# Scheduling and slot use of the activation sums for the seven-product gate projections

A Trainium2 kernel in Tile, reviewed for correctness before it was run.

## The reference

~~~python
import jax, jax.numpy as jnp
from jax import lax
import numpy as np
D_MODEL = 2048
BATCH = 1
SEQ = 256
DEPTH = 1
MEM_LEN = 256
RMS_EPS = 1e-6
MLSTM_HEADS = 4
MLSTM_WIDTH = D_MODEL // 2
MLSTM_V_DIM = MLSTM_WIDTH // MLSTM_HEADS
MLSTM_QK_DIM = MLSTM_V_DIM // 2
MLSTM_QK_WIDTH = MLSTM_HEADS * MLSTM_QK_DIM
MLSTM_CHUNK = 64
GATE_SOFTCAP = 15.0
RWKV_WIDTH = D_MODEL // 2
RWKV_HEAD = 64
RWKV_HEADS = RWKV_WIDTH // RWKV_HEAD
RWKV_DECAY_RANK = 64
RWKV_A_RANK = 64
RWKV_GATE_RANK = 160
RWKV_GN_EPS = 64e-5
MLSTM_COLS = (MLSTM_QK_WIDTH, MLSTM_QK_WIDTH, MLSTM_WIDTH, MLSTM_WIDTH, MLSTM_HEADS, MLSTM_HEADS)
RWKV_COLS = (RWKV_WIDTH, RWKV_WIDTH, RWKV_WIDTH, RWKV_DECAY_RANK, RWKV_A_RANK, RWKV_GATE_RANK)
MLSTM_TOTAL = sum(MLSTM_COLS)
RWKV_TOTAL = sum(RWKV_COLS)
GATE_TOTAL = 2 * D_MODEL
IN_COLS = MLSTM_TOTAL + RWKV_TOTAL + GATE_TOTAL
XATTN_HEADS = 4
XATTN_HEAD_DIM = 128
XATTN_WIDTH = XATTN_HEADS * XATTN_HEAD_DIM
D_FF = 4 * D_MODEL
CONV_WIDTH = 3
kernel_name = "hybrid_mlstm_rwkv7_gated_xattn_convffn"
def rms_norm(x, g):
    xf = x.astype(jnp.float32)
    y = xf * lax.rsqrt(jnp.mean(xf * xf, axis=-1, keepdims=True) + RMS_EPS)
    return (y * g).astype(x.dtype)
def split_cols(t, sizes):
    idx = [int(i) for i in np.cumsum(sizes)[:-1]]
    return jnp.split(t, idx, axis=-1)
def shift_right(t, n):
    return jnp.pad(t, ((0, 0), (n, 0), (0, 0)))[:, : t.shape[1]]
def softcap(t, cap):
    return cap * jnp.tanh(t / cap)
def mlstm_chunkwise(q, k, v, ig, logf):
    B, S, H, dk = q.shape
    dv = v.shape[-1]
    L = MLSTM_CHUNK
    NC = S // L
    def to_chunks(t):
        return t.reshape(B, NC, L, H, t.shape[-1]).transpose(1, 0, 3, 2, 4)
    def gate_chunks(t):
        return t.reshape(B, NC, L, H).transpose(1, 0, 3, 2)
    causal = jnp.tril(jnp.ones((L, L), dtype=bool))
    def body(carry, inp):
        C, n, m = carry
        qc, kc, vc, ic, fc = inp
        b = jnp.cumsum(fc, axis=-1)
        dmat = jnp.where(causal, b[..., :, None] - b[..., None, :] + ic[..., None, :], -jnp.inf)
        inter = b + m[..., None]
        m_t = jnp.maximum(inter, jnp.max(dmat, axis=-1))
        dexp = jnp.exp(dmat - m_t[..., None])
        w_inter = jnp.exp(inter - m_t)
        s = jnp.einsum('bhtd,bhsd->bhts', qc, kc) * dexp
        num = w_inter[..., None] * jnp.einsum('bhvd,bhtd->bhtv', C, qc) + jnp.einsum('bhts,bhsv->bhtv', s, vc)
        den = w_inter * jnp.einsum('bhd,bhtd->bht', n, qc) + jnp.sum(s, axis=-1)
        h = num / jnp.maximum(jnp.abs(den), jnp.exp(-m_t))[..., None]
        bL = b[..., -1]
        gs = bL[..., None] - b + ic
        m_new = jnp.maximum(bL + m, jnp.max(gs, axis=-1))
        carry_w = jnp.exp(bL + m - m_new)
        ws = jnp.exp(gs - m_new[..., None])
        C = carry_w[..., None, None] * C + jnp.einsum('bhs,bhsv,bhsd->bhvd', ws, vc, kc)
        n = carry_w[..., None] * n + jnp.einsum('bhs,bhsd->bhd', ws, kc)
        return (C, n, m_new), h
    init = (jnp.zeros((B, H, dv, dk), jnp.float32), jnp.zeros((B, H, dk), jnp.float32), jnp.zeros((B, H), jnp.float32))
    _, h = lax.scan(body, init, (to_chunks(q), to_chunks(k), to_chunks(v), gate_chunks(ig), gate_chunks(logf)))
    return h.transpose(1, 0, 3, 2, 4).reshape(B, S, H, dv)
def rwkv7_scan(r, w, k, v, kk, kka):
    B, S, H, N = r.shape
    def step(state, inp):
        rt, wt, kt, vt, kkt, kat = inp
        state = (state * wt[:, :, None, :]
                 - jnp.einsum('bhvk,bhk->bhv', state, kkt)[..., None] * kat[:, :, None, :]
                 + vt[..., None] * kt[:, :, None, :])
        return state, jnp.einsum('bhvk,bhk->bhv', state, rt)
    seq_major = lambda t: t.transpose(1, 0, 2, 3)
    init = jnp.zeros((B, H, N, N), jnp.float32)
    _, y = lax.scan(step, init, tuple(seq_major(t) for t in (r, w, k, v, kk, kka)))
    return y.transpose(1, 0, 2, 3)
def hybrid_mixer(h, w_in, b_i, b_f, head_norm, mu, w0, w_up, a0, a_up, g_up, k_k, k_a, r_k, ln_g, ln_b,
                 w_branch_a, w_branch_b, w_out):
    B, S, _ = h.shape
    f32 = jnp.float32
    proj = h @ w_in
    mlstm_p, rwkv_p, gate_p = split_cols(proj, (MLSTM_TOTAL, RWKV_TOTAL, GATE_TOTAL))
    q, k, v, o, ir, fr = split_cols(mlstm_p, MLSTM_COLS)
    q = q.reshape(B, S, MLSTM_HEADS, MLSTM_QK_DIM).astype(f32)
    k = k.reshape(B, S, MLSTM_HEADS, MLSTM_QK_DIM).astype(f32) * (MLSTM_QK_DIM ** -0.5)
    v = v.reshape(B, S, MLSTM_HEADS, MLSTM_V_DIM).astype(f32)
    ig = softcap((ir + b_i).astype(f32), GATE_SOFTCAP)
    logf = jax.nn.log_sigmoid(softcap((fr + b_f).astype(f32), GATE_SOFTCAP))
    hm = mlstm_chunkwise(q, k, v, ig, logf)
    hm = hm * lax.rsqrt(jnp.mean(hm * hm, axis=-1, keepdims=True) + RMS_EPS) * head_norm.reshape(MLSTM_HEADS, MLSTM_V_DIM)
    ha = (jax.nn.sigmoid(o.astype(f32)) * hm.reshape(B, S, MLSTM_WIDTH)).astype(h.dtype)
    rp = rwkv_p + (shift_right(rwkv_p, 1) - rwkv_p) * mu
    r, kr, vr, wl, al, gl = split_cols(rp, RWKV_COLS)
    w_log = -jax.nn.softplus(-(w0 + jnp.tanh(wl) @ w_up)) - 0.5
    decay = jnp.exp(-jnp.exp(w_log.astype(f32)))
    a = jax.nn.sigmoid(a0 + al @ a_up)
    g = jax.nn.sigmoid(gl) @ g_up
    heads = lambda t: t.reshape(B, S, RWKV_HEADS, RWKV_HEAD).astype(f32)
    per_head = lambda p: p.reshape(RWKV_HEADS, RWKV_HEAD).astype(f32)
    kk = heads(kr * k_k)
    kk = kk / jnp.maximum(jnp.linalg.norm(kk, axis=-1, keepdims=True), 1e-12)
    a_h = heads(a)
    kr = heads(kr * (1.0 + (a - 1.0) * k_a))
    r_h, v_h = heads(r), heads(vr)
    y = rwkv7_scan(r_h, heads(decay), kr, v_h, kk, kk * a_h)
    mean = jnp.mean(y, axis=-1, keepdims=True)
    var = jnp.mean(jnp.square(y - mean), axis=-1, keepdims=True)
    y = (y - mean) * lax.rsqrt(var + RWKV_GN_EPS) * per_head(ln_g) + per_head(ln_b)
    y = y + jnp.sum(r_h * kr * r_k.astype(f32), axis=-1, keepdims=True) * v_h
    hb = (y.reshape(B, S, RWKV_WIDTH) * g).astype(h.dtype)
    g_a, g_b = split_cols(gate_p, (D_MODEL, D_MODEL))
    merged = jax.nn.sigmoid(g_a) * (ha @ w_branch_a) + jax.nn.sigmoid(g_b) * (hb @ w_branch_b)
    return merged @ w_out
def cross_attention(h, mem_n, wq, wkv, wo):
    B, S, _ = h.shape
    M = mem_n.shape[1]
    q = (h @ wq).reshape(B, S, XATTN_HEADS, XATTN_HEAD_DIM)
    k, v = split_cols(mem_n @ wkv, (XATTN_WIDTH, XATTN_WIDTH))
    k = k.reshape(B, M, XATTN_HEADS, XATTN_HEAD_DIM)
    v = v.reshape(B, M, XATTN_HEADS, XATTN_HEAD_DIM)
    scores = jnp.einsum('bshd,bmhd->bhsm', q, k).astype(jnp.float32) * (XATTN_HEAD_DIM ** -0.5)
    p = jax.nn.softmax(scores, axis=-1).astype(v.dtype)
    o = jnp.einsum('bhsm,bmhd->bshd', p, v).reshape(B, S, XATTN_WIDTH)
    return o @ wo
def conv_glu_ffn(h, w_up, conv_w, conv_b, w_down):
    u = h @ w_up
    uc = conv_b + sum(conv_w[j] * shift_right(u, CONV_WIDTH - 1 - j) for j in range(CONV_WIDTH))
    gate, up = split_cols(uc, (D_FF, D_FF))
    return (jax.nn.gelu(gate, approximate=True) * up) @ w_down
def setup_inputs(seed: int = 0) -> dict:
    key = jax.random.key(seed)
    ks = iter(jax.random.split(key, 40))
    nrm = lambda shape, scale: scale * jax.random.normal(next(ks), shape, jnp.float32)
    gain = lambda n: 1.0 + nrm((DEPTH, n), 0.05)
    Dp = DEPTH
    conv_w = nrm((Dp, CONV_WIDTH, 2 * D_FF), 0.2).at[:, CONV_WIDTH - 1].add(1.0)
    return {
        "x": nrm((BATCH, SEQ, D_MODEL), 1.0),
        "mem": nrm((BATCH, MEM_LEN, D_MODEL), 1.0),
        "mix_pre_norm": gain(D_MODEL),
        "w_in": nrm((Dp, D_MODEL, IN_COLS), D_MODEL ** -0.5),
        "mlstm_b_i": nrm((Dp, MLSTM_HEADS), 0.1),
        "mlstm_b_f": jnp.linspace(3.0, 6.0, MLSTM_HEADS)[None] + nrm((Dp, MLSTM_HEADS), 0.1),
        "mlstm_head_norm": gain(MLSTM_WIDTH),
        "rwkv_mu": jax.random.uniform(next(ks), (Dp, RWKV_TOTAL), jnp.float32),
        "rwkv_w0": (-6.5 + 5.0 * jnp.linspace(0.0, 1.0, RWKV_WIDTH) ** 0.85)[None] + nrm((Dp, RWKV_WIDTH), 0.1),
        "rwkv_w_up": nrm((Dp, RWKV_DECAY_RANK, RWKV_WIDTH), 0.5 * RWKV_DECAY_RANK ** -0.5),
        "rwkv_a0": nrm((Dp, RWKV_WIDTH), 0.1),
        "rwkv_a_up": nrm((Dp, RWKV_A_RANK, RWKV_WIDTH), RWKV_A_RANK ** -0.5),
        "rwkv_g_up": nrm((Dp, RWKV_GATE_RANK, RWKV_WIDTH), RWKV_GATE_RANK ** -0.5),
        "rwkv_k_k": 0.85 + nrm((Dp, RWKV_WIDTH), 0.05),
        "rwkv_k_a": 1.0 + nrm((Dp, RWKV_WIDTH), 0.05),
        "rwkv_r_k": nrm((Dp, RWKV_HEADS, RWKV_HEAD), 0.1),
        "rwkv_ln_g": gain(RWKV_WIDTH),
        "rwkv_ln_b": nrm((Dp, RWKV_WIDTH), 0.02),
        "w_branch_a": nrm((Dp, MLSTM_WIDTH, D_MODEL), MLSTM_WIDTH ** -0.5),
        "w_branch_b": nrm((Dp, RWKV_WIDTH, D_MODEL), RWKV_WIDTH ** -0.5),
        "w_mix_out": nrm((Dp, D_MODEL, D_MODEL), D_MODEL ** -0.5),
        "mix_post_norm": gain(D_MODEL),
        "xattn_pre_norm": gain(D_MODEL),
        "mem_norm": gain(D_MODEL),
        "xattn_wq": nrm((Dp, D_MODEL, XATTN_WIDTH), D_MODEL ** -0.5),
        "xattn_wkv": nrm((Dp, D_MODEL, 2 * XATTN_WIDTH), D_MODEL ** -0.5),
        "xattn_wo": nrm((Dp, XATTN_WIDTH, D_MODEL), XATTN_WIDTH ** -0.5),
        "xattn_post_norm": gain(D_MODEL),
        "ffn_pre_norm": gain(D_MODEL),
        "ffn_w_up": nrm((Dp, D_MODEL, 2 * D_FF), D_MODEL ** -0.5),
        "ffn_conv_w": conv_w,
        "ffn_conv_b": nrm((Dp, 2 * D_FF), 0.02),
        "ffn_w_down": nrm((Dp, D_FF, D_MODEL), D_FF ** -0.5),
        "ffn_post_norm": gain(D_MODEL),
    }
def reference(x, mem, mix_pre_norm, w_in, mlstm_b_i, mlstm_b_f, mlstm_head_norm, rwkv_mu, rwkv_w0, rwkv_w_up,
              rwkv_a0, rwkv_a_up, rwkv_g_up, rwkv_k_k, rwkv_k_a, rwkv_r_k, rwkv_ln_g, rwkv_ln_b, w_branch_a,
              w_branch_b, w_mix_out, mix_post_norm, xattn_pre_norm, mem_norm, xattn_wq, xattn_wkv, xattn_wo,
              xattn_post_norm, ffn_pre_norm, ffn_w_up, ffn_conv_w, ffn_conv_b, ffn_w_down, ffn_post_norm):
    for l in range(DEPTH):
        h = rms_norm(x, mix_pre_norm[l])
        y = hybrid_mixer(h, w_in[l], mlstm_b_i[l], mlstm_b_f[l], mlstm_head_norm[l], rwkv_mu[l], rwkv_w0[l],
                         rwkv_w_up[l], rwkv_a0[l], rwkv_a_up[l], rwkv_g_up[l], rwkv_k_k[l], rwkv_k_a[l],
                         rwkv_r_k[l], rwkv_ln_g[l], rwkv_ln_b[l], w_branch_a[l], w_branch_b[l], w_mix_out[l])
        x = x + rms_norm(y, mix_post_norm[l])
        h = rms_norm(x, xattn_pre_norm[l])
        m = rms_norm(mem, mem_norm[l])
        x = x + rms_norm(cross_attention(h, m, xattn_wq[l], xattn_wkv[l], xattn_wo[l]), xattn_post_norm[l])
        h = rms_norm(x, ffn_pre_norm[l])
        x = x + rms_norm(conv_glu_ffn(h, ffn_w_up[l], ffn_conv_w[l], ffn_conv_b[l], ffn_w_down[l]), ffn_post_norm[l])
    return x
_drawn_inputs = setup_inputs
def setup_inputs(seed=0):
    import zlib
    import numpy as np
    out = dict(_drawn_inputs(seed))
    spreads = {}
    factors = {'mlstm_b_i': 64.0,
     'rwkv_w_up': 3.209,
     'rwkv_k_k': 9.985,
     'rwkv_ln_b': 4.984,
     'ffn_conv_b': 4.148}
    for name, (base, spread) in spreads.items():
        noise = np.random.default_rng([zlib.crc32(name.encode()), seed]).standard_normal(out[name].shape)
        drawn = base * np.exp(spread * noise) if base else spread * noise
        out[name] = __import__('jax').numpy.asarray(drawn.astype(out[name].dtype))
    for name, factor in factors.items():
        out[name] = (out[name] * factor).astype(out[name].dtype)
    return out
~~~

## The kernel before

This version deadlocked:

~~~text
DeadlockException: Deadlock detected!
Tile sy_3860 (needed by I-3861, InstTensorTensor from kernel.py::53) is waiting for a slot of tag 'big' of pool 'mp' (bufs=2); all of that tag's slots are held by BK_1309, KR_1308.
Tile raw_3866 (needed by I-3867, InstDMACopy from kernel.py::432) is waiting for a slot of tag 'raw' (without tag= or offset=, a tile's tag is its name) of pool 'wp' (bufs=4); all of that tag's slots are held by raw_3743, raw_3775, raw_3793, raw_3837.
If the tiles on a line above must be live at the same time, raise bufs= for their tag or give some of them another tag.
  line 2061, in kernel: with tile.TileContext(nc) as tc:
~~~

Parts that the change does not touch are left out, as marked.

~~~python
import math
from contextlib import ExitStack
import numpy as np
import concourse.bass as bass
import concourse.tile as tile
from concourse import mybir
F32 = mybir.dt.float32
F32R = mybir.dt.float32r
AF = mybir.ActivationFunctionType
ALU = mybir.AluOpType
AX = mybir.AxisListType
P = 128
D = 2048
S = 256
KD = D // P
EPS = 1e-6
GN_EPS = 64e-5
CAP = 15.0
DECAY = -math.exp(-0.5)
DFF = 8192
NSM = 296
LEAD = 5
_COLS = [
# ... lines 24 to 27 left out
PC = {}
# ... lines 29 to 32 left out
NPAR = _o
_CC = [("id", 128), ("sm", 64), ("im", 64), ("bd", 64)]
CC = {}
# ... lines 36 to 39 left out
NCON = _o
# ... lines 41 to 54 left out
class Spread:
    RATE_D, RATE_A, CAP, DEBT = 790.0, 820.0, 1200.0, -700.0
# ... lines 57 to 61 left out
    def _piece(self, s):
# ... lines 63 to 65 left out
        except StopIteration:
            s["done"] = True
        self.cd -= self.dve.spent - d0
        self.ca -= self.act.spent - a0
        if s["done"]:
            for l in (self.bulk, self.back, self.chains):
                if s in l:
                    l.remove(s)
    def add(self, gen, chain=0, phase=0, back=False, ahead_of=None):
        s = {"gen": gen, "done": False, "gap": chain, "next": self.tick + phase}
        if ahead_of in self.back:
            self.back.insert(self.back.index(ahead_of), s)
        else:
            (self.chains if chain else self.back if back else self.bulk).append(s)
        return s
    def own(self, gen):
        return {"gen": gen, "done": False}
    def half(self, front=False):
        self.tick += 1
# ... lines 85 to 87 left out
        for s in self.bulk[:1] + self.back[:2]:
            if self.cd > 0 and self.ca > 0 and not s["done"]:
                had = self.cd, self.ca
                self._piece(s)
# ... lines 92 to 97 left out
    def until(self, s, ready):
        while not ready():
            self._piece(s)
    def patience(self, s, n):
        for _ in range(n):
            if s["done"]:
                break
            yield
        self.need(s)
    def need(self, s):
        while s and not s["done"]:
            if s in self.bulk:
                self._piece(self.bulk[0])
# ... lines 111 to 118 left out
def _layer(ctx, tc, nc, d, dbg):
# ... lines 120 to 122 left out
    cp = ctx.enter_context(tc.tile_pool(name="cp", bufs=1))
    wp = ctx.enter_context(tc.tile_pool(name="wp", bufs=4))
    mp = ctx.enter_context(tc.tile_pool(name="mp", bufs=1))
    pp = ctx.enter_context(tc.tile_pool(name="pp", bufs=4, space=bass.MemoryType.PSUM))
    dp = ctx.enter_context(tc.tile_pool(name="dp", bufs=1, space=bass.MemoryType.DRAM))
    def U(name, shape=None, dt=F32):
        return mp.tile(shape or [P, 8, S], dt, tag="U", bufs=7, name=name)
    def T2(name, shape=None, dt=F32):
        return mp.tile(shape or [P, 2, S], dt, tag="T2", bufs=6, name=name)
    def big(name, shape=None, dt=F32):
        return mp.tile(shape or [P, KD, S], dt, tag="big", bufs=2, name=name)
    def hT(name):
        return mp.tile([P, 2, KD, S], F32R, tag="hT", bufs=1, name=name)
    def C(name, tag, shape=None, dt=F32):
        return mp.tile(shape or [P, S], dt, tag=tag, bufs=1, name=name)
    def small(name, shape, bufs=2):
        return mp.tile(shape, F32, tag="sm_" + name, bufs=bufs, name=name)
    def acc(name, shape=None):
        return pp.tile(shape or [P, 512], F32, tag="acc", bufs=4, name=name)
    def aux(name, shape=None):
        return pp.tile(shape or [P, 512], F32, tag="aux", bufs=4, name=name)
# ... lines 144 to 149 left out
    par = cp.tile([P, NPAR], F32, name="par")
    con = cp.tile([P, NCON], F32, name="con")
# ... lines 152 to 158 left out
    ones = cp.tile([P, 1], F32, name="ones")
    pool.memset(ones, 1.0)
    mhalf = cp.tile([P, 16], F32, name="mhalf")
# ... lines 162 to 164 left out
    bones = cp.tile([P, P], F32R, name="bones")
# ... lines 166 to 173 left out
    om = cp.tile([P, 27], F32, name="om")
    oka = cp.tile([P, 8], F32, name="oka")
# ... lines 176 to 211 left out
    class Stat:
        def __init__(self, name, tag="ysb1", sq="au", home=None):
            self.name, self.tag, self.sq, self.home = name, tag, sq, home
            self.rc = cp.tile([P, 2], F32, name=name + "_c")
            self.n = 0
            self.done = False
        def start(self):
            self.acc = C(self.name, self.tag, [P, 2, S])
# ... lines 220 to 233 left out
        def last(self, src, tag, meanwhile):
# ... lines 235 to 241 left out
            self.root(q)
            self.done = True
        def root(self, q):
            self.rb = C(self.name + "_b", self.home, [P, S]) if self.home else \
                cp.tile([P, S], F32, tag="strb", bufs=1, name=self.name + "_b")
            act.activation(self.rb, q, AF.Ln, scale=1.0 / D, bias=epsc)
            act.activation(self.rb, self.rb, AF.Exp, scale=-0.5)
        def column(self):
# ... lines 250 to 254 left out
            rstd_of(self.rc, q, D)
            self.done = True
        def rows(self, n, m, front=True):
            self.fold()
            for _ in range(n):
                yield
            while front and not side.front:
                yield
            if not front:
                side.ahead()
            q = aux("st", [P, S])
            mm(q, ones.broadcast_to((P, P)), self.parts[0])
            self.root(q)
            for _ in range(m):
                yield
            self.done = True
        def row(self):
            q = aux("stb", [P, S])
# ... lines 273 to 275 left out
        def column_of_sums(self, n=1, m=1, front=False):
            self.fold()
            for _ in range(n):
                yield
            while front and not side.front:
                yield
            self.column()
            self.done = False
            for _ in range(m):
                yield
            self.done = True
        def finish(self, n=2, m=2):
            yield from self.column_of_sums(n - 1, m, True)
            self.rb = cp.tile([P, S], F32, tag="strb", bufs=1, name=self.name + "_b")
            dve.tensor_copy(self.rb, self.row())
            yield
    blocks = []
    def block(kind, srcs, xs, evac, before=None, cols=512, pool_=None, pre=None, bankwise=False, tail=0,
              two=False, wide=None, seven=None, half=None):
        blocks.append(dict(kind=kind, srcs=srcs, xs=xs, evac=evac, before=before, cols=cols,
                           pool=pool_ or acc, pre=pre, task=None, bankwise=bankwise, tail=tail, two=two, wide=wide is not None, xw=wide,
                           seven=seven, half=half))
        return blocks[-1]
    class Half:
        at = (0, 2, 4, 6)
        def __init__(self, blk):
            self.w = d["w_in"][blk]
            self.q = dp.tile([P, len(self.at), 1024], F32, name=f"h{blk}")
            self.new = True
        def srcs(self):
            out = []
            for c in range(self.w.shape[0]):
                out.append(self.w[c])
                if c in self.at:
                    out.append(self.q[:, self.at.index(c)].rearrange("p (k c) -> p k c", k=2))
            self.pairs = [c + self.at.index(c) for c in self.at]
            return out
        def make(self):
            s = self.w[self.at[0]:self.at[-1] + 1:2].rearrange("n p k c -> p n (k c)")
            q = self.q
            for j in range(2):
                sp.dma_start(q[:, :, j * 256:j * 256 + 256], s[:, :, 0:256])
            yield
            sp.dma_start(q[:, :, 512:], s[:, :, 512:])
            yield
            pool.dma_start(q[:, :, 0:512], s[:, :, 256:768], accum_op=ALU.add)
            yield
            pool.dma_start(q[:, :, 512:768], q[:, :, 0:256], accum_op=ALU.add)
            yield
            pool.dma_start(q[:, :, 768:], q[:, :, 512:768], accum_op=ALU.add)
            yield
        def products(self, banks, ci, k, first, w, t):
            n = self.at.index(k // 2)
            if self.new:
                self.more = [aux("more") for _ in range(2)]
            x = [v[:, k:k + 2].rearrange("p k (t s) -> p (k t) s", t=2) for v in (hh, hl)]
            sa = [M["sx"][:, n, j] for j in range(2)]
            old = [banks[g // 2][:, g % 2 * 256:g % 2 * 256 + 256] for g in range(4)]
            more = [self.more[g // 2][:, g % 2 * 256:g % 2 * 256 + 256] for g in range(4)]
            col = lambda v, g: [u[:, g // 2, g % 2 * 256:g % 2 * 256 + 256] for u in v]
            prods = [(old[1], x, 2, col(w, 3)), (more[0], x, 0, col(w, 1)),
                     (old[0], sa, 3, col(w, 2)), (more[1], sa, 2, col(t, 2)), (more[2], sa, 1, col(t, 0)),
                     (more[3], sa, 0, col(t, 1)), (old[3], x, 3, col(t, 3))]
            lead = [first, self.new, False, False, self.new, False, first]
            order = [(0, 0, 0), (0, 1, 0), (0, 0, 1), (1, 0, 0), (1, 1, 0), (1, 0, 1)]
            order += [(p, 0, j) for p in (2, 3, 4, 5) for j in range(2)] + [(p, 1, 0) for p in (2, 3, 4, 5)]
            order += [(6, 0, 0), (6, 1, 0), (6, 0, 1)]
            end = ci == self.pairs[-1]
            for p, i, j in order:
                o, v, f, u = prods[p]
                mm(o, v[i][:, f], turns(u[j]), start=lead[p] and i == j == 0,
                   stop=end and p in (1, 3, 4, 5) and (i if p > 1 else j) == 1)
            self.new = False
        def join(self, banks):
            more = [self.more[g // 2][:, g % 2 * 256:g % 2 * 256 + 256] for g in range(4)]
            s = mp.tile([P, 4, 256], F32, tag="au1", bufs=1, name="sj")
            act.copy(s[:, 1], more[0])
            dve.tensor_add(s[:, 3], s[:, 1], more[1])
            act.copy(s[:, 0], more[2])
            yield
            dve.tensor_sub(s[:, 0], s[:, 0], s[:, 3])
            dve.tensor_sub(s[:, 3], s[:, 3], more[3])
            dve.tensor_add(s[:, 2], s[:, 0], more[3])
            yield
            for t in range(2):
                v = banks[t].rearrange("p (k c) -> p k c", k=2)
                dve.tensor_add(v, v, s[:, t * 2:t * 2 + 2])
            yield
    def half_sums(at):
        M["sx"] = mx = big("sx", [P, 4, 2, 4, P], F32R)
        for n, c in enumerate(at):
            tmp = big("sy", [P, 2, 2, S]) if n == 0 else tmp
            x = tmp[:, 0].rearrange("p k (t s) -> p (k t) s", t=2)
            f = tmp[:, 1].rearrange("p k (t s) -> p (k t) s", t=2)
            k = c * 2
            dve.tensor_add(tmp[:, 0], hh[:, k:k + 2], hl[:, k:k + 2])
            yield
            dve.tensor_sub(f[:, 0:2], x[:, 1:2].broadcast_to((P, 2, P)), x[:, 0:4:3])
            dve.tensor_sub(f[:, 2], f[:, 1], x[:, 0])
            yield
            dve.tensor_add(f[:, 3], x[:, 2], f[:, 2])
            act.copy(mx[:, n, 0], f)
            yield
            dve.tensor_sub(mx[:, n, 1], f, mx[:, n, 0])
            yield
    class Feed:
        def __init__(self):
            a, g = blocks[0]["srcs"], blocks[1]["srcs"]
            self.src = a[:LEAD] + [c for p in zip(a[LEAD:], g) for c in p] + g[len(a) - LEAD:]
            self.src += [s for b in blocks[2:] for s in b["srcs"]]
            n, self.pairs, self.preps, self.jobs, self.halves = sum(len(b["srcs"]) for b in blocks[:2]), {}, [], [], []
            for b in blocks[2:]:
                if b["seven"]:
                    for k in b["seven"]["at"]:
                        self.pairs[n + k], self.pairs[n + k + 1] = 0, 1
                        last = self.preps[-1]["c"] if self.preps else 0
                        self.preps.append(dict(next=max(n + k - 4, last + 2, n + 6), c=n + k, gen=self.prepare(n + k, k), steps=0, loads=0))
                if b["half"]:
                    self.halves.append(b["half"].make())
                n += len(b["srcs"])
            self.down = n - 128
            self.sums = {p["c"]: self.weight_sums(p["c"]) for p in self.preps}
            d0 = self.down
            h = d0 - sum(len(b["half"].at) for b in blocks if b["half"])
            starts = [62, 77, h - 370, h - 355, h - 340] + list(range(d0 - 304, d0 + 60, 15))
            for p, e in zip(self.preps, starts):
                for at in (0, 4, 6, 7, 8, 10, 12):
                    self.jobs.append((e + at, self.sums[p["c"]][3]))
            for e, gens in enumerate(zip(*[[(g, m) for m in range(5)] for g in self.halves])):
                for j, (g, _) in enumerate(gens):
                    self.jobs.append((HALF_AT[e] + j, g))
            self.jobs.sort(key=lambda t: t[0])
            self.raw, self.st, self.nd, self.ns, self.nl, self.nop = {}, {}, 0, 0, 0, 0
        def dma(self, upto):
            while self.nd <= min(upto, len(self.src) - 1):
                s = self.src[self.nd]
                if self.nd in self.pairs:
                    self.nd += 1
                    continue
                if s.shape[-1] == NSM:
                    c = self.nop
                    self.nop += 1
                    r = op[c][:, :, S:]
                    if c == 0:
                        act.dma_start(ws0, d["w_s0"])
                        act.activation(mhalf[:, 0:1], mhalf[:, 0:1], AF.Copy)
                        act.dma_start(r[:, 1], s[:, 1])
                        for j in range(2):
                            sp.dma_start(xq[0][:, j], d["op"][0, :, j, 0:S])
                    elif c == 1:
                        sp.dma_start(op[1][:, 0], d["op"][1, :, 0])
                        act.dma_start(op[1][:, 1], d["op"][1, :, 1])
                    else:
                        sp.dma_start(op[c], d["op"][c])
                else:
                    r = wp.tile(list(s.shape), F32, tag="raw", bufs=4, name="raw")
                    sp.dma_start(r, s)
                self.raw[self.nd] = r
                self.nd += 1
        def staged(self, name, r):
            w = wp.tile([P, 1024], F32R, tag=name, bufs=5, name=name)
            k, c = r.shape[1:]
            return w[:, 0:k * c].rearrange("p (k c) -> p k c", k=k)
        def pieces(self, n, *v):
            return [[t[:, k] for t in v] for k in range(2)] if n == LEAD + 1 else [v]
        def hi(self, upto):
            while self.ns <= min(upto, len(self.src) - 1):
                self.dma(self.ns)
                r = self.raw[self.ns]
# ... lines 445 to 469 left out
        def weight_sums(self, c):
            a, b = self.src[c][:, 0], self.src[c + 1][:, 0]
            q, r = [dp.tile([P, 1024], F32, name=f"{n}{c}") for n in "qr"]
# ... lines 473 to 489 left out
        def make_sums(self, i):
            while self.jobs and self.jobs[0][0] <= i:
                next(self.jobs.pop(0)[1])
        def pair_loads(self, i):
            old = dict(c=-2, steps=4, loads=4)
            for p in self.preps:
                c = p["c"]
                q, f, g, _ = self.sums[c]
                while p["loads"] < 4 and old["loads"] == 4 and i >= max(c - 12, self.down + 2):
                    n = p["loads"]
                    if n < 2 and self.nl <= old["c"] + n or n > 1 and old["steps"] < (2, 4)[n - 2]:
# ... lines 501 to 519 left out
        def ahead_of_pairs(self, i):
            for p in self.preps:
                while p["next"] <= i and p["steps"] < 4:
                    p["next"] += 1
                    p["steps"] += 1
# ... lines 525 to 544 left out
        def lo(self, upto):
            self.hi(upto)
            while self.nl <= min(upto, len(self.src) - 1):
                r = self.raw.pop(self.nl)
                wl = self.staged("wl", r)
# ... lines 550 to 561 left out
    def seven_products(b, banks, ci, w0h, w0l, w1h, w1l):
        sv = b["seven"]
        new = "more" not in sv
        if new:
            sv["ready"]()
# ... lines 567 to 578 left out
        for n, ((o, x, w), i, j) in enumerate(order):
            mm(o, x[i], turns(w[j]), start=new and o in more and i == j == 0,
               stop=ci == sv["at"][-1] and o in more and (i if o is not more[0] else j) == 1)
            if n in (5, 11, 17):
                side.half()
# ... lines 584 to 595 left out
    def run():
# ... lines 597 to 602 left out
        def work(b):
# ... lines 604 to 616 left out
            if b["half"]:
                nk -= 2 * len(b["half"].at)
            k = 0
            nt = len(b["srcs"]) if b["bankwise"] else b["tail"]
# ... lines 621 to 623 left out
            for ci, s in enumerate(b["srcs"]):
                if skip:
                    skip = False
                    continue
                join = b["seven"] and ci - b["seven"]["at"][-1]
                second = b["two"] and ci % 2
                if second:
                    k -= s.shape[1]
                if b["pre"]:
                    b["pre"](ci, feed)
                pair = 1 if b["seven"] and ci in b["seven"]["at"] or b["half"] and ci in b["half"].pairs else 0
                feed.lo(i + 1 + pair)
                side.half(True)
# ... lines 637 to 654 left out
                if b["half"] and pair:
# ... lines 656 to 658 left out
                    continue
                if b["seven"] and ci in b["seven"]["at"]:
                    seven_products(b, banks, ci, wh, wl, *feed.st.pop(i + 1))
                    k, i, skip = k + 2, i + 2, True
                    yield
                    continue
                for kj in range(s.shape[1]):
# ... lines 666 to 673 left out
                    elif b["kind"] == "fm":
                        xh, xl = turns(xh), turns(xl)
                        for m in range(nm):
# ... lines 677 to 679 left out
                            mm(o, a, xh, start=(first and m % 2 == 0), stop=False)
                            if not (b["two"] and ci == 0):
                                mm(o, a, xl, start=False, stop=False)
                            mm(o, c, xh, start=False, stop=last)
# ... lines 684 to 699 left out
                    k += 1
                    if kj + 1 < s.shape[1] and (not b["wide"] or kj % 2):
                        side.half()
                i += 1
# ... lines 704 to 762 left out
    NX = S + NSM
    op = [big("op0", [P, 3, 2, NX]), big("op1", [P, 3, 2, NX])]
    op = [op[c // 3][:, c % 3] for c in range(6)] + [U(f"op{c}", [P, 2, NX]) for c in (6, 7)]
    xq = [o[:, :, 0:S] for o in op]
# ... lines 767 to 791 left out
    def pre_r0(ci, feed):
# ... lines 793 to 799 left out
        if ci == 4:
            sp.dma_start(up[64:128], d["a_up"])
    M, tasks = {}, {}
    flip = [0]
    def PR():
# ... lines 805 to 812 left out
    def sm_evac(ps):
# ... lines 814 to 832 left out
        R = [T2("rows") for _ in range(4)]
        M["rows"] = R
        tasks["gates"] = side.add(gates(), chain=1)
        act.copy(R[0][0:4, 0], q[1][0:4, 1])
        act.copy(R[0][0:4, 1], q[2][0:4, 0])
        act.activation(wa[0:64], wa[0:64], AF.Tanh)
        tasks["smr"] = side.add(sm_rest(wa, gl0, gl1), back=True)
        yield
    def sm_rest(wa, gl0, gl1):
# ... lines 842 to 853 left out
        for _ in range(6):
            yield
        for i, (name, bias) in enumerate((("lw", "w0"), ("at", "a0"))):
            o = M[name] = U(name)
            for p4 in range(2):
# ... lines 859 to 874 left out
    cols = cp.tile([P, 8, 4], F32, name="cols")
    enm = cp.tile([P, 2, 4], F32, name="enm")
    IS, YQ, YF = 6, 2, 2
    CI = {(0, 0): 0, (0, 1): 1, (0, 2): 2, (0, 3): 3, (1, 2): 4, (1, 3): 5}
    id4 = cp.tile([4, 4], F32R, name="id4")
    def gates():
        act.copy(id4, con[0:4, 0:4])
        RT = M["rows"]
        R = [RT[i // 2][0:4, i % 2] for i in range(8)]
# ... lines 884 to 975 left out
    pce = cp.tile([P, 8, 4], F32, name="pce")
# ... lines 977 to 989 left out
    def k_evac(hf):
        def gen(ps):
            if hf == 0:
                M["KR"] = big("KR", [P, 8, 4, 2, 64])
                M["BK"] = big("BK", [P, 8, 4, 2, 64])
            kr = M["BK"].rearrange("p a c s t -> p a (c s t)")
            for g in range(2):
# ... lines 997 to 1003 left out
            for g in range(2):
                tasks["k"] = side.add(k_group(hf * 4 + g * 2), back=True)
            if hf == 1:
                tasks["inv"] = side.add(inverses(), back=True)
        return gen
    def k_group(p0):
        yield from side.patience(tasks["smr"], 60)
        KR, BK, at, lw, rr = M["KR"], M["BK"], M["at"], M["lw"], M["rr"]
        ss = slice(p0, p0 + 2)
        yield from side.patience(tasks["gates"], 60)
        if p0 == 0:
            tables("natural_log_exp_and_others")
# ... lines 1016 to 1037 left out
        for j in range(2):
            act.activation(k2[:, j], at[:, p0 + j], AF.Identity, scale=pcol("ka", p0 + j), bias=oka[:, p0 + j:p0 + j + 1])
        dve.tensor_mul(kk, kk, nr)
        dve.tensor_mul(KR8[:, :, 1], f8(rr[:, ss]), f8(ep))
# ... lines 1042 to 1047 left out
        act.activation(nr, cum, AF.Exp, scale=-DECAY)
        dve.tensor_mul(kk, kk, at[:, ss])
        yield
        for e in range(2):
# ... lines 1052 to 1068 left out
    def inverses():
        yield from side.patience(tasks["k"], 60)
        KR, BK = M["KR"], M["BK"]
        flat = lambda v: v.rearrange("p a b -> p (a b)")
        L = C("L", "au0", [P, 32, 32])
# ... lines 1074 to 1089 left out
        A = C("A", "au1", [P, 32, 32])
        dve.transpose(flat(A), flat(comp))
        yield
        tmp = C("tmp", "bg0", [P, 1024])
        for j in range(31):
            n = j + 1, 31 - j
            o = tmp[:, 0:n[0] * n[1]].rearrange("p (r i) -> p r i", r=n[0])
            dve.tensor_tensor(o, L[:, 0:j + 1, j].unsqueeze(2).broadcast_to((P,) + n),
                              A[:, j, j + 1:32].unsqueeze(1).broadcast_to((P,) + n), op=ALU.mult)
# ... lines 1099 to 1112 left out
    def start_rwkv():
        if M.get("inv") and ("v", 0) in M and ("v", 1) in M and 0 not in tasks:
            tasks[0] = tasks[1] = side.add(together([rwkv(0), rwkv(1)]), chain=3, phase=4)
    def together(gens):
        while gens:
            for g in list(gens):
                try:
# ... lines 1120 to 1123 left out
    def v_evac(hf):
        def gen(ps):
# ... lines 1126 to 1144 left out
            start_rwkv()
            tasks["bon", hf] = side.add(bonus(hf), back=True)
        return gen
    def bonus(hf):
        yield from side.patience(tasks["k"], 60)
        M["bv"] = M["vT"]
        for g in range(2):
# ... lines 1152 to 1155 left out
    T = [cp.tile([P, 4, 64], F32, name=f"T{hf}") for hf in range(2)]
    def rwkv(hf):
        KR, BK = M["KR"], M["BK"]
# ... lines 1159 to 1167 left out
        for c in range(4):
# ... lines 1169 to 1250 left out
            if c == 1:
                side.need(tasks["bon", hf])
                bv = M["bv"]
            tt = c // 2
# ... lines 1255 to 1282 left out
        if ("r", 1 - hf) in M:
            tasks["hb"] = side.add(hb_split(), back=True)
    def q_evac(i):
        def gen(ps):
            if i == 0:
                yield from side.patience(tasks["k"], 12)
                M["qk"] = U("qk")
            qk = M["qk"]
# ... lines 1291 to 1294 left out
            if i == 1:
                side.need(tasks["gates"])
                for _ in range(3):
                    yield
# ... lines 1299 to 1314 left out
    def o_evac(n):
        def gen(ps):
            if n == 0:
                side.need(tasks["bon", 1])
                M["so"] = U("so", [P, 2, 1024])
            for t in range(2):
# ... lines 1321 to 1418 left out
    def gate_evac(i, cb):
        def gen(ps):
            if (i, cb) in HALF:
                yield from HALF[i, cb].join(ps)
            sg = M["sg", i, cb] = [T2("sg", [P, 512]) for _ in range(2)]
            for t in range(2):
# ... lines 1425 to 1427 left out
    def br_evac(i, cb):
        def gen(ps):
# ... lines 1430 to 1434 left out
            if cb % 2 == 0 and i == 1:
                M["mg"].append(big(f"mg{cb // 2}", [P, 2, 8, S], F32R))
            for t in range(2):
                pa = M["pa"][t][:, cb * 512:cb * 512 + 512]
# ... lines 1439 to 1494 left out
    class Residual:
        def __init__(self, st, key, st2, hi, lo, gname, early):
# ... lines 1497 to 1499 left out
            if early:
                self.task = side.add(self.run(), chain=1)
            else:
                self.task = side.own(self.run())
        def run(self):
            st, key, hi, lo, gname = self.a
            z, xr = M[key], M["xr"]
            for _ in range(10):
                if st.done:
                    break
                yield
            while not st.done:
                side._piece(side.bulk[0])
            rb = st.rb
            if not self.early:
                keep_warm(7)
            def parts(i, js=(0, 1)):
# ... lines 1517 to 1547 left out
            scale(1)
            yield
            for i in range(1, 8):
                if i == 1:
                    add(1)
                if i < 7:
                    scale(i + 1)
                    add(i + 1)
                parts(i)
                if i == 1 and not self.early:
                    side.more()
                if i == 6:
                    self.stats = side.add(self.squares(), chain=1)
                yield
        def squares(self):
            for i in range(8):
                self.st2.add(part(M["xr"], i))
                if i < 7:
                    yield
            yield from self.st2.rows(6 if self.early else 2, 1)
        def wait(self, n):
            for _ in range(n):
                if self.stats and self.stats["done"]:
                    break
                yield
            side.need(self.task)
            side.need(self.stats)
        def tile(self, k):
            n = min(k // 2 + (3 if self.early else 2), 8)
            side.until(self.task, lambda: self.ready >= n)
            return self.a[2][:, k], self.a[3][:, k]
    block("tm", [d["op"][c, :, :, S:] for c in range(8)], xs0, sm_evac, cols=NSM, pre=pre_sm)
    for hf in range(2):
        block("fm", W("w_in", hf), xs0, r_evac(hf), pre=pre_r0 if hf == 0 else None)
    for hf in range(2):
        block("fm", W("w_in", 2 + hf), xs0, k_evac(hf))
    for hf in range(2):
        block("fm", W("w_in", 4 + hf), xs0, v_evac(hf))
    def drain_bulk():
        while side.bulk:
            side._piece(side.bulk[0])
    block("fm", W("w_in", 6), xs0, q_evac(0))
    block("fm", W("w_in", 7), xs0, q_evac(1), )
    for n in range(2):
        block("tm", W("w_in", 8 + n), xs0, vm_evac(n))
    for n in range(2):
        o1 = block("tm", W("w_in", 10 + n), xs0, o_evac(n))
    def need_hb():
        for hf in range(2):
            side.need(tasks[hf])
        side.need(tasks["hb"])
    sty = Stat("sty", home="bg1")
    stm = Stat("stm", "ysb0")
    def mem_prep():
        mx = hT("mx")
        M["mh"], M["ml"] = mx[:, 0], mx[:, 1]
        ts = []
        for c in range(10):
            if c % 2 == 0 and c < 8:
                ts.append(C("mem", f"bg{c // 2 % 2}", [P, 4, S]))
                sp.dma_start(ts[c // 2], d["mem"][:, c * 2:c * 2 + 4])
            if c >= 2:
                t = ts[c // 2 - 1][:, c % 2 * 2:c % 2 * 2 + 2]
                for j in range(2):
                    k = c * 2 - 4 + j
                    split_gain(M["mh"][:, k], M["ml"][:, k], t[:, j], pcol("mg", k))
                stm.add(t)
            yield
        yield from stm.finish()
    def start_mem():
        tasks["mem"] = side.add(mem_prep(), chain=3)
    def gated(i, cb, before):
        xs = lambda k: (M[("ha", "hb")[i]][0][:, k], M[("ha", "hb")[i]][1][:, k])
        return block("tm", W("w_br", i * 4 + cb), xs, br_evac(i, cb), before=before)
    def start_half():
        tasks["sx"] = side.add(half_sums(Half.at), chain=3)
    AHEAD = 2
    HALF, HALF_AT, SX_AT = dict.fromkeys([(1, 2), (1, 3)]), (124, 129, 134, 139, 144), (0, 0)
    for i in range(2):
        for cb in range(4 + AHEAD):
            if cb >= AHEAD:
                before = None
                if cb == AHEAD:
                    before = need_hb if i else lambda: side.need(o1["task"])
                br = gated(i, cb - AHEAD, before)
            if cb < 4:
                n, before = 12 + i * 4 + cb, None
                if (i, cb) in HALF:
                    h = HALF[i, cb] = Half(n)
                if (i, cb) == SX_AT:
                    before = start_half
                elif (i, cb) == min(HALF):
                    before = lambda: side.need(tasks["sx"])
                block("tm", h.srcs() if (i, cb) in HALF else W("w_in", n), xs0, gate_evac(i, cb), before=before, half=HALF.get((i, cb)))
    br["before"] = start_mem
    def load_x():
        tables("natural_log_exp_and_others")
        M["xr"] = [U("xr0"), U("xr1")]
        for i in range(2):
            for k in range(2):
                sp.dma_start(M["xr"][i].rearrange("p (c k) s -> p c k s", c=4)[:, :, k],
                             d["op"][i * 4:i * 4 + 4, :, k, 0:S].rearrange("c p s -> p c s"))
    def mo_xs(k):
        if k == 12:
            side.need(br["task"])
        return mgp(k)[:, 0], mgp(k)[:, 1]
    mgp = lambda k: M["mg"][k // 8][:, :, k % 8]
    block("fm", W("w_mo", 0), mo_xs, y_evac(0, sty, "z1", "postg"))
    for b in range(2, 8):
        block("fm", W("w_mw", b - 2), mo_xs, y_evac(b, sty, "z1", "postg", True), before=load_x if b == 2 else None,
              cols=256, wide=mgp)
    stx = Stat("stx")
    mxs = lambda k: (M["mh"][:, k], M["ml"][:, k])
    def start_res1():
        side.need(tasks["mem"])
        M["qh"] = big("qh", dt=F32R), big("ql", dt=F32R)
        M["res"] = Residual(sty, "z1", stx, M["qh"][0], M["qh"][1], "xg", True)
    def kx_evac(ps):
        M["kT"] = [T2("kT") for _ in range(2)]
        for g in range(2):
            times(M["kT"][g], ps[g], stm.rb)
        yield
    def qx_evac(ps):
        yield from M["res"].wait(16)
        while not side.front:
            yield
        M["qT"] = [T2("qT") for _ in range(2)]
        for g in range(2):
            dve.tensor_mul(M["qT"][g], ps[g], bc(stx.rb, 2))
        for _ in range(2):
            yield
        tasks["sm"] = side.add(stagger([softmax(h) for h in range(4)]), chain=1)
    def vx_evac(ps):
        xv = C("xv", "bg0", [P, 2, 512])
        M["xv"] = [xv[:, t] for t in range(2)]
        for t in range(2):
            act.activation(M["xv"][t], ps[t], AF.Copy, scale=stm.rc[:, t:t + 1])
        yield
    def stagger(gens):
        live, left = [], list(gens)
        while live or left:
            if left and side.front:
                live.append(left.pop(0))
            for g in list(live):
                try:
                    next(g)
                except StopIteration:
                    live.remove(g)
            yield
    def softmax(h):
        sc = 128 ** -0.5
        qT, kT = M["qT"], M["kT"]
        q = aux("xsc", [P, 2, S])
# ... lines 1701 to 1739 left out
    block("fm", W("w_xq", 0), lambda k: M["res"].tile(k), qx_evac)
    xv = block("tm", W("w_xv", 0), mxs, vx_evac)
    st3 = Stat("st3")
    def need_o():
        side.need(tasks["sm"])
        side.need(xv["task"])
        side.need(side.add(xo()))
# ... lines 1747 to 1758 left out
    def actile(k):
        while len(M["ac"]) <= (k // 16 if k < 32 else 2 + (k - 32) // 8):
            n = len(M["ac"])
            M["ac"].append(big("ac") if n < 2 else U("ac"))
        return M["ac"][k // 16][:, k % 16] if k < 32 else M["ac"][2 + (k - 32) // 8][:, (k - 32) % 8]
    def fu_evac(b):
        def gen(ps):
# ... lines 1766 to 1780 left out
            if b == 0:
                yield from M["res"].wait(30)
                side.add(x_tokens(), chain=6, phase=40)
            dve.tensor_mul(us[0], ps[0], bc(stf.rb, 2))
            yield
# ... lines 1786 to 1819 left out
    def fu_xs(f):
        def xs(k):
# ... lines 1822 to 1824 left out
            return M["res"].tile(k)
# ... lines 1826 to 1834 left out
    SEVEN = list(range(8, 62, 4)), list(range(8, 58, 4))
    def acs(e, n):
        return M["ac"][e // 16][:, e % 16:e % 16 + n] if e < 32 else M["ac"][2 + (e - 32) // 8][:, e % 8:e % 8 + n]
    def asplit(k):
        if k not in M["as"]:
# ... lines 1840 to 1843 left out
            a = [M["as2"][:, j] if n % 2 else mp.tile([P, 1024], F32R, tag=f"au{j}", bufs=1, name="as") for j in range(2)]
# ... lines 1845 to 1884 left out
    def room():
        end = mp.tile([P, 2 * KD * S], F32, tag="hT", bufs=1, name="end")
# ... lines 1887 to 1895 left out
    def fd_evac(n):
        def gen(ps):
            if n:
                M["z3", 1] = big("z31", [P, 2, 1024])
            z = M["z3", n]
            def squares(g):
# ... lines 1902 to 1973 left out
    for n in range(2):
        fd.append(block("tm", W("w_fd", n), ax(n), fd_evac(n), cols=1024, pool_=acc if n else aux,
                        tail=4 if n else 0, seven=dict(at=SEVEN[n], pool=aux if n else acc, ready=fd_ready(n))))
    run()
    drain_bulk()
# ... lines 1979 to 2052 left out
def kernel(**inputs):
# ... lines 2054 to 2057 left out
    d = {k[3:-5]: nc.dram_tensor(k, v.shape, mybir.dt.from_np(v.dtype), kind="ExternalInput").ap()
         for k, v in arrays.items()}
    d["out"] = nc.dram_tensor("out_0_dram", (2, P, D), F32, kind="ExternalOutput").ap()
# ... lines 2061 to 2065 left out
~~~

## The change

Two gate projection blocks compute half of their contraction with a seven-product block scheme. It needs sums of activation blocks (`sx`, made through the scratch `sy`) held in the two-slot tag `big`. The change starts this preparation at gate block (1, 0) instead of (0, 0) and lets it idle until both RWKV scans are done, so that `KR` and `BK` have had their last use. It then runs one piece per tick, so the sums are ready before block (1, 2).

~~~diff
--- before.py
+++ after.py
@@ -361,11 +361,13 @@
                 v = banks[t].rearrange("p (k c) -> p k c", k=2)
                 dve.tensor_add(v, v, s[:, t * 2:t * 2 + 2])
             yield
     def half_sums(at):
+        while not (tasks[0]["done"] and tasks[1]["done"]):
+            yield
+        tmp = big("sy", [P, 2, 2, S])
         M["sx"] = mx = big("sx", [P, 4, 2, 4, P], F32R)
         for n, c in enumerate(at):
-            tmp = big("sy", [P, 2, 2, S]) if n == 0 else tmp
             x = tmp[:, 0].rearrange("p k (t s) -> p (k t) s", t=2)
             f = tmp[:, 1].rearrange("p k (t s) -> p (k t) s", t=2)
             k = c * 2
             dve.tensor_add(tmp[:, 0], hh[:, k:k + 2], hl[:, k:k + 2])
@@ -1619,11 +1621,11 @@
     def gated(i, cb, before):
         xs = lambda k: (M[("ha", "hb")[i]][0][:, k], M[("ha", "hb")[i]][1][:, k])
         return block("tm", W("w_br", i * 4 + cb), xs, br_evac(i, cb), before=before)
     def start_half():
-        tasks["sx"] = side.add(half_sums(Half.at), chain=3)
+        tasks["sx"] = side.add(half_sums(Half.at), chain=1)
     AHEAD = 2
-    HALF, HALF_AT, SX_AT = dict.fromkeys([(1, 2), (1, 3)]), (124, 129, 134, 139, 144), (0, 0)
+    HALF, HALF_AT, SX_AT = dict.fromkeys([(1, 2), (1, 3)]), (124, 129, 134, 139, 144), (1, 0)
     for i in range(2):
         for cb in range(4 + AHEAD):
             if cb >= AHEAD:
                 before = None
~~~

## The check

The check is the build for the chip, then a run in the instruction-level simulator with its race detector on. The run must end, and the outputs must be finite and agree with the reference within bounds. The ways it can end:

A. it passes
B. a data race: two accesses to the same memory (SBUF, PSUM or DRAM) that nothing orders, a PSUM bank conflict among them
C. a semaphore race: a wait that different increments can meet, or an increment or clear that is not ordered with a wait and can change what the wait sees
D. deadlock or hang: instructions wait on each other for ever, whether the build finds the cycle, the simulator stops, or the run times out
E. NaN or inf turns up in an output or on the way
F. wrong values: finite, but they differ from the reference by more than the check allows
G. a read of memory that was never written or still holds another tile's data, or an access out of bounds
H. the build refuses the kernel: no space, an operand or instruction that the hardware rules do not allow, or a check of the builder such as low-precision accumulation
I. the chip stops the program with an error

## The review, before the run

**Slots of `big` (bufs=2).** This is where the earlier build stopped: `sy` was requested while `KR` and `BK` still had scan instructions to come. The visible order of owners is now `op0`/`op1`, `KR`/`BK`, `sy`/`sx`, `mg0`/`mg1`, `qh`/`ql`, the first two `ac`, `z31`.

- `sy`, `sx`: `while not (tasks[0]["done"] and tasks[1]["done"])` puts their first writes after every scan instruction in program order. The visible users of `KR` and `BK` are `k_evac`, `k_group`, `inverses` and `rwkv`, all emitted by then. Both slots can drain.
- `mg0`: written by the evacuation of branch block (1, 0). The next block, gate (1, 2), first calls `side.need(tasks["sx"])`. All accesses to `sy` are then emitted before that evacuation gets ticks, so `mg0` takes the slot of `sy`.
- `mg1`: written by the evacuation of branch (1, 2), which follows gate (1, 3) in the list. The last reads of `sx` are the products of gate (1, 3), so its slot drains.
- Sizes: `sx` is 4·2·4·128 = 4096 words, equal to 16·256. `sy` is 1024 words.

**Can the wait spin for ever?** `side.need(tasks["sx"])` would loop if the scans were unfinished. Branch (1, 0) precedes gate (1, 2), and its `before` is `need_hb`, which completes both scans. `tasks[0]` should exist well before gate (1, 0). The inverses are queued around source 40, while gate (1, 0) starts at source 152.

**Lifetime of `hh`/`hl`.** `mx` reuses tag `hT` only from `start_mem`, at branch (1, 3). The sums and all gate products are emitted before that.

**Algebra.** Take A[t,k] and B[k,n].
- The activation sums are f0=A10−A00, f1=A10−A11, f2=f1−A00, f3=A01+f2.
- `Half.make` gives t0=B00+B01, t1=B00+B10, t2=t0+B10, t3=t2+B11.
- With U=`more[0]`+`more[1]`, `join` adds `more[2]`−U to C00, `more[0]` to C01, `more[2]`−U+`more[3]` to C10, and U−`more[3]` to C11.
- Expanding gives A00B00+A01B10, A00B01+A01B11, A10B00+A11B10 and A10B01+A11B11. All four are right.
- `join` uses the old s3 for s0 before s3 is changed. Each product keeps three high/low passes.

**PSUM bits.** In each `more` bank the first half carries `start` and the second half follows without it, overwriting clear bits. `old[1]` starts bank 0 before `old[0]`. `old[3]` starts bank 1, and `old[2]` gets nothing until the next ordinary chunk. That 512-column matmul overwrites its clear half and adds to its set half, which the Trainium skill's PSUM page describes as behaviour per quadrant and column. The last chunk is ordinary, so the main groups close there.

**PSUM and scratch slots.** Two `more` tiles per block give at most four from two blocks, equal to `aux` bufs=4. The `au1` scratch in `join` should be released before `mem_prep` starts its statistics. Branch (1, 3) needs the accumulator banks that the evacuation of gate (1, 3) gives up.

**DRAM sums.** The five steps of each `Half.make` run at source indices 124 to 145. The first derived source is near 173. The derived buffers are tracked tiles with separate names, and every accumulate has disjoint source and destination.

**Uninitialised reads.** `f[0:2]`, `f[2]` and `f[3]` are all written before the copy. Both levels of `sx` are written for n=0..3. All four parts of `s` in `join` are written before use.

**Build.** The earlier failure came on leaving the tile context, so the whole trace had already run with these shapes and operands.

**Least trust.** The `big` handover deserves the least trust. If the unseen `hb_split` still touched `KR` or `BK`, the scan flags would come too early and `half_sums`, now at one piece per tick, could overtake it. Nothing visible does so; the names and the chosen guard point to the scans as last users. The second doubt is emission order in other single-slot tags, since moving these pieces changes the interleaving.

Chances: A 0.65, B 0.02, C 0.01, D 0.19, E 0.01, F 0.06, G 0.02, H 0.03, I 0.01.

Forecast: A

## The result

The version passed the check.

## Why

**What the earlier build shows.** In code order `KR` and `BK` come first, written from `k_evac` on and read through the scans. `sy` comes later, written by the first `dve.tensor_add(tmp[:, 0], ...)` of `half_sums`. The message has `sy` waiting for a slot of `big` (bufs=2), with both slots held by `BK` and `KR`.

The start was then gate block (0, 0), with nothing tied to the scans. The likely reading is that scan steps using `KR` and `BK` were still to be emitted, so their release lay behind `sy` in code order. The `raw` line is a second blocked stream. How the two were linked is not shown.

**The slots of `big`.** `while not (tasks[0]["done"] and tasks[1]["done"])` now holds back the first write until the `rwkv` generators are exhausted. A `done` flag says that the instructions are emitted, not executed. That suffices here: every scan access then precedes `sy` in code order, so the release needs no later work from the scans. Without this line nothing in `half_sums` itself keeps `sy` behind the scans; that variant is not run.

Moving `tmp = big("sy", ...)` out of the loop repairs nothing by itself. A slot is given at the first write, and `sy` was already written before `sx` in the old order.

**The wait itself.** Counting the block loop with `AHEAD = 2`, the second half is gate (1, 0), gate (1, 1), branch (1, 0), gate (1, 2), branch (1, 1), gate (1, 3), branches (1, 2) and (1, 3).

`need_hb` stands before branch (1, 0) and forces both scans to their end. `side.need(tasks["sx"])` stands before gate (1, 2), after it. With `AHEAD = 3`, gate (1, 2) would come ahead of branch (1, 0). The forced wait could then step a generator that only yields; not run.

**The lookup `tasks[0]`.** It must exist when the generator takes its first step. Gate (1, 0) begins at source 152 if each gate block has 8 sources and each branch block 4. The trace ended without a missing key, which closes this.

**The next owners.** `mg0` is first written in the evacuation of branch (1, 0), and `mg1` in that of branch (1, 2). Forcing the sums before gate (1, 2) is meant to put the last access to `sy` ahead of `mg0`. The products of gate (1, 3) precede the evacuation that writes `mg1`. A later `need` could have left `mg0` waiting for `sy` pieces not yet emitted.

**Numbers.** `join` subtracts the old `s[:, 3]` in `dve.tensor_sub(s[:, 0], s[:, 0], s[:, 3])` before `s[:, 3]` is changed. Swapping that line with the next would add `more[3]` to `s[:, 0]`, where it does not belong, and twice to `s[:, 2]`. The earlier build stopped before any comparison, so this pass is the first evidence shown for the seven-product values.

**Not settled.** No run separates the guard, the later `SX_AT` and `chain=1`. The guard with the old start, or the later start without the guard, is not run. Whether the change is faster is not shown either.

## On a chip

The pass leaves a chip run open: nothing shown ran on one, and no timing is given. The half products rely on columns whose written-bits another product's `start` cleared; the Trainium skill's PSUM page reports that per-bank, per-quadrant behaviour as measured on trn2, so this reliance has support outside the simulator.

## The review in hindsight

The forecast was right. Two steps decided it. The first listed the owners of `big` in order and put `sy` and `sx` after all scan instructions "in program order". The second asked "Can the wait spin for ever?" and answered from block order: `need_hb` at branch (1, 0) stands ahead of `side.need(tasks["sx"])` at gate (1, 2).

It also drew a useful inference from the earlier traceback: that build failed on leaving the tile context, so shapes and operands had already been traced.

The doubt kept for `hb_split`, whose body is left out, was fair, and the pass removes it as a cause of deadlock here. The review did not say that the moved `big("sy", ...)` call changes nothing by itself, because `sy` was already the first of the two to be written. That is a small omission in explaining which part of the change mattered.

## What to carry to other kernels

When work that writes into a rotating tag is moved and the engines issue in the written order, list the tag's owners by first write and check that no last use of the old owner has to wait behind the new owner's first write, most simply by emitting every last use before it. A flag saying that a generator is exhausted covers that generator's own uses, so look for uses of the old owner in other generators too. Then check that any forced wait on the new work comes after whatever makes its guard true, or the guard can spin while the kernel is being built.
